# A change to a kernel

A Trainium2 kernel in Tile. Each change is traced through the code before it is run; then its result is given, and at the end why.

## The inputs

From the reference program:

~~~python
D_MODEL = 1024
BATCH = 1
SEQ = 512
DEPTH = 1
HEAD_DIM = 64
N_FOX_HEADS = 8
N_SB_HEADS = 8
FOX_WIDTH = N_FOX_HEADS * HEAD_DIM
SB_WIDTH = N_SB_HEADS * HEAD_DIM
IN_COLS = 3 * FOX_WIDTH + N_FOX_HEADS + 3 * SB_WIDTH + 2 * D_MODEL
D_FF = 2816
CONV_WIDTH = 3
Q_BLOCK = 128
LN_EPS = 1e-5
N_MOD = 6
DEEPNORM_ALPHA = (2.0 * DEPTH) ** 0.25
DEEPNORM_BETA = (8.0 * DEPTH) ** -0.25
ATTN_SCALE = HEAD_DIM ** -0.5
kernel_name = "fox_stickbreak_gated_hybrid_deepnorm_adaln"
_drawn_inputs = setup_inputs
def setup_inputs(seed: int = 0) -> dict:
    key = jax.random.key(seed)
    ks = jax.random.split(key, 17)
    f32 = jnp.float32
    d = D_MODEL
    nrm = lambda k, shape, s: jax.random.normal(k, shape, f32) * s
    return {
        "x": nrm(ks[0], (BATCH, SEQ, d), 1.0),
        "c": nrm(ks[1], (BATCH, d), 1.0),
        "w_ada": nrm(ks[2], (d, N_MOD * d), 0.1 * d ** -0.5),
        "b_ada": nrm(ks[3], (N_MOD * d,), 0.01),
        "w_in": nrm(ks[4], (d, IN_COLS), d ** -0.5),
        "b_forget": jnp.linspace(1.0, 5.0, N_FOX_HEADS, dtype=f32) + nrm(ks[5], (N_FOX_HEADS,), 0.1),
        "w_fox_proj": nrm(ks[6], (FOX_WIDTH, d), FOX_WIDTH ** -0.5),
        "w_sb_proj": nrm(ks[7], (SB_WIDTH, d), SB_WIDTH ** -0.5),
        "w_o": nrm(ks[8], (d, d), DEEPNORM_BETA * d ** -0.5),
        "ln1_g": 1.0 + nrm(ks[9], (d,), 0.02),
        "ln1_b": nrm(ks[10], (d,), 0.02),
        "w_up": nrm(ks[11], (d, 2 * D_FF), d ** -0.5),
        "conv_w": nrm(ks[12], (CONV_WIDTH, 2 * D_FF), CONV_WIDTH ** -0.5),
        "conv_b": nrm(ks[13], (2 * D_FF,), 0.01),
        "w_down": nrm(ks[14], (D_FF, d), DEEPNORM_BETA * D_FF ** -0.5),
        "ln2_g": 1.0 + nrm(ks[15], (d,), 0.02),
        "ln2_b": nrm(ks[16], (d,), 0.02),
    }
def setup_inputs(seed=0):
    import zlib
    import numpy as np
    out = dict(_drawn_inputs(seed))
    spreads = {}
    factors = {'b_ada': 6.635,
     'ln1_g': 2.728,
     'ln1_b': 2.798,
     'conv_b': 8.0,
     'ln2_g': 2.859,
     'ln2_b': 2.858}
    for name, (base, spread) in spreads.items():
        noise = np.random.default_rng([zlib.crc32(name.encode()), seed]).standard_normal(out[name].shape)
        drawn = base * np.exp(spread * noise) if base else spread * noise
        out[name] = __import__('jax').numpy.asarray(drawn.astype(out[name].dtype))
    for name, factor in factors.items():
        out[name] = (out[name] * factor).astype(out[name].dtype)
    return out
~~~

## The kernel

This version passes the check below. Parts that the changes do not touch are left out, as marked.

~~~python
from contextlib import ExitStack
import concourse.bass as bass
import concourse.tile as tile
from concourse import mybir
from concourse.masks import make_identity
from concourse._compat import with_exitstack
F32 = mybir.dt.float32
F32R = mybir.dt.float32r
BF16 = mybir.dt.bfloat16
AF = mybir.ActivationFunctionType
ALU = mybir.AluOpType
AX = mybir.AxisListType
PSUM = bass.MemoryType.PSUM
P = 128
T = 512
D = 1024
KT = D // P
NB = T // P
DFF = 2816
FT = DFF // P
FP = FT // 2
H = T // 2
NH = 8
ALPHA = 2.0 ** 0.25
EPS = 1e-5
NEG = -1.0e30
W1C = 904
NG = 5
PAIRS = [(1, p) for p in range(4)] + [(0, p) for p in range(4)]
TILES = [(c, p) for p in range(1, 8) for c in "qk"]
TILES += [("sb", j) for j in range(NG, KT)] + [("fox", j) for j in range(KT)]
NZ = 58
LOADS = 5
WBUFS = 3
AHEAD = 2
NSPLIT = 3
LATE = 8
ROWS = (3, 4)
EARLY = 2
GS = 7
SS = 10
GTILES = (3, 5, 7, 8, 12, 16, 20, 24)
WARM = 10
CUT = 5
FILL = (15, 18, 18), (11, 11, 11)
@with_exitstack
def layer_kernel(ctx: ExitStack, tc: tile.TileContext, out, xT, x, cT, crow, wa0, wa1, bcol, w1, wct, wv, bf,
                 wp, wo, lncol, lnrow, wup, cwb, wdp):
    nc = tc.nc
    ctx.enter_context(tc.manual_schedule(engines={nc.sync.engine}))
    V, S, G, PE = nc.vector, nc.scalar, nc.gpsimd, nc.tensor
    cons = ctx.enter_context(tc.tile_pool(name="cons", bufs=1))
    t13 = [tc.dram_tile([P, 1024], F32, name=f"t13_{p}") for p in range(FP)]
    wgt = [tc.dram_tile([P, 512], F32, name=f"wgt_{q}") for q in range(FP)]
    t24 = tc.dram_tile([P, 1024], F32, name="t24")
    grow = [tc.dram_tile([1, D], F32, name=f"grow{i}") for i in range(2)]
    st1 = ExitStack()
    stg = ctx.enter_context(tc.tile_pool(name="stg", bufs=1))
    pp = ctx.enter_context(tc.tile_pool(name="pp", bufs=8, space=PSUM))
    zp = ctx.enter_context(tc.tile_pool(name="zp", bufs=1))
    pre = st1.enter_context(tc.tile_pool(name="pre", bufs=1))
    st0 = ExitStack()
    early = st0.enter_context(tc.tile_pool(name="early", bufs=1))
    cnt = [0]
    def nm(s):
        cnt[0] += 1
        return f"{s}_{cnt[0]}"
    def bank():
        return pp.tile([P, 512], F32, name=nm("ps"), tag="ps")
    def paced(start, after):
        d = mybir.DependencyInfo(mybir.DependencyClass.Sync, mybir.DependencyReason.DATA)
        tc.add_manual_dep(start.ins, after.ins.name, d, reason="paced")
    def const(shape, dt, s):
        return cons.tile(shape, dt, name=s, tag=s)
    def fl(ap):
        return ap.bitcast(F32)
    def hi_of(o, i, scale=1.0):
        S.activation(o, i, AF.Copy, scale=scale)
    def lo_of(o, i, hi):
        state["read"] = V.tensor_tensor(o, i, fl(hi), ALU.subtract)
        return state["read"]
    def preset(shape, dt, s):
        return pre.tile(shape, dt, name=s, tag=s)
    cbc = preset([P, D], F32, "cbc")
    cbr = early.tile([1, D], F32, name="cbr", tag="cbr")
    nc.sync.dma_start(cbr, crow)
    cTs = const([P, KT], F32, "cTs")
    bcols = const([P, 6, KT], F32, "bcols")
    bcd = S.dma_start(bcols, bcol)
    warm = early.tile([P, 512], BF16, name="warm", tag="warm")
    V.memset(warm, 0.0)
    ident = const([P, P], F32, "ident")
    ones = const([P, P], F32, "ones")
    G.memset(ones, 1.0)
    sgt = const([P, 1], F32, "sgt")
    with tc.issue_after(bcd.ins):
        S.activation(sgt, ones[:, 0:1], AF.Sigmoid)
    make_identity(nc, ident)
    mska = preset([P, 512], F32, "mska")
    G.memset(mska, 0.0)
    tri = mska[:, 384:512]
    G.affine_select(tri, tri, pattern=[[-1, P]], compare_op=ALU.is_ge, fill=NEG, base=0, channel_multiplier=1)
    dg = preset([P, 512], F32, "dg")
    G.memset(dg[:, 0:384], 0.0)
    G.tensor_copy(dg[:, 384:512], ident)
    bfs = const([NH, 1], F32, "bfs")
    modc = const([P, 4, KT], F32, "modc")
    modr = const([P, 6, KT, 2], F32, "modr")
    gcol = const([P, 2, KT], F32, "gcol")
    def z(dt, s, shape=(P, 512)):
        return zp.tile(list(shape), dt, name=nm(s), tag="z", bufs=NZ)
    def mm3(ps, wh, wl, ah, al, first, last):
        PE.matmul(ps, wh, ah, start=first, stop=False)
        PE.matmul(ps, wh, al, start=False, stop=False)
        return PE.matmul(ps, wl, ah, start=False, stop=last)
    reads, held = [], []
    state = {"load": 0, "proc": 0}
    items, depth = [], [LOADS - 1]
    def add_item(src, proc, cols=1024):
        items.append([src, proc, cols, None, None])
        return len(items) - 1
    def weights(i, ahead=AHEAD):
        while state["load"] < min(len(items), i + depth[0]):
            it = items[state["load"]]
            if it[2] == 512:
                late = state.get("late")
                it[3] = late.tile([P, 512], F32, name=nm("rl"), tag="rl", bufs=4) if late else z(F32, "rs")
            else:
                it[3] = stg.tile([P, 1024], F32, name=nm("raw"), tag="raw", bufs=LOADS)
            c = 0
            for src in it[0] if isinstance(it[0], list) else [it[0]]:
                w = src.shape[-1]
                d = nc.sync.dma_start(it[3][:, c : c + w], src)
                c += w
                if depth[0] < LOADS and state["load"] >= depth[0]:
                    if reads[state["load"] - depth[0]] is None:
                        release()
                    paced(d, reads[state["load"] - depth[0]])
            if len(it) > 5:
                G.dma_start(it[3], it[5], accum_op=ALU.add)
            state["load"] += 1
            while state["proc"] <= state["load"] - depth[0]:
                process()
        while state["proc"] < min(len(items), i + 1 + ahead):
            process()
        return items[i][4]
    def release():
        while held:
            k = held.pop(0)
            with tc.issue_after(state["read"].ins):
                items[k][1](items[k][3])
            reads[k] = state["read"]
    def process():
# ... lines 154 to 159 left out
        if state["proc"] < EARLY:
            with tc.issue_after(state["k" if state["proc"] else "after"].ins):
                it[4] = it[1](it[3])
        else:
            it[4] = it[1](it[3])
        state["proc"] += 1
        reads.append(state["read"])
        release()
    def split_proc(r, cols=1024):
        h = stg.tile([P, 1024], F32R, name=nm("wh"), tag="wh", bufs=WBUFS)
        l = stg.tile([P, 1024], F32R, name=nm("wl"), tag="wl", bufs=WBUFS)
        state["hi"] = S.activation(h[:, 0:cols], r[:, 0:cols], AF.Copy)
        lo_of(l[:, 0:cols], r[:, 0:cols], h[:, 0:cols])
        return h, l
# ... lines 174 to 176 left out
    fpad = early.tile([P, KT, P], F32R, name="fpad", tag="fpad")
    G.memset(fl(fpad), 0.0)
    for e in range(2):
        c = slice(e * 512, (e + 1) * 512)
        PE.matmul(grp[e], ones[0:1, :], cbr[:, c], start=True, stop=True)
        S.activation(cbc[:, c], grp[e], AF.Copy)
    for n in range(WARM):
        PE.matmul(grp[5], warm[:, 0:P], warm, start=True, stop=True)
    def mod_sum(w, col, wt, c, e):
        o = modr[:, w, col, e : e + 1]
        state["read"] = V.scalar_tensor_tensor(wt[:, c], wt[:, c], 1.0, cbc[:, c], ALU.mult, ALU.mult, accum_out=o)
        return state["read"]
    def mod_col(w, col, wt):
        mod_sum(w, col, wt, slice(0, D), 0)
        b, o = bcols[:, w, col : col + 1], modc[:, w, col : col + 1]
        return V.tensor_tensor(o, modr[:, w, col, 0:1], b, ALU.add)
    def first_load(j):
        wa = [early.tile([P, D], F32, name=nm("wa"), tag="wa", bufs=5) for _ in range(2)]
        r = stg.tile([P, 1024], F32, name=nm("raw"), tag="raw", bufs=LOADS)
        xt = z(F32, "xt")
        if j == 0:
            for e in range(2):
                c = slice(e * 512, (e + 1) * 512)
                for q in range(2):
                    nc.sync.dma_start(wa[q][:, c], wa0[j, q][:, c])
            nc.sync.dma_start(r[:, 0:384], w1[j][:, 0:384])
            nc.sync.dma_start(xt, xT[j * P : (j + 1) * P, :])
            nc.sync.dma_start(r[:, 384:W1C], w1[j][:, 384:W1C])
        else:
            nc.sync.dma_start(wa[0], wa0[j, 0])
            if j == 1:
                nc.sync.dma_start(wa[1], wa0[j, 1])
            nc.sync.dma_start(r[:, 0:W1C], w1[j])
            if j > 1:
                nc.sync.dma_start(wa[1], wa0[j, 1])
            nc.sync.dma_start(xt, xT[j * P : (j + 1) * P, :])
            if j == 6:
                nc.sync.dma_start(cTs, cT)
                nc.sync.dma_start(bfs, bf)
        pend[j] = [wa, xt, r]
    def first_acc(j):
        wa = pend[j][0]
        if j == 0:
            for e in range(2):
                for q in range(2):
                    s = mod_sum(q, j, wa[q], slice(e * 512, (e + 1) * 512), e)
            with tc.issue_after(s.ins):
                for q in (1, 3, 4, 5):
                    V.tensor_scalar_add(bcols[:, q, :], bcols[:, q, :], 1.0)
            for q in range(2):
                raw = modr[:, q, j, :]
                state["modc"] = V.scalar_tensor_tensor(modc[:, q, j : j + 1], raw[:, 0:1], raw[:, 1:2], bcols[:, q, j : j + 1], ALU.add, ALU.add)
        else:
            mod_col(0, j, wa[0])
            state["modc"] = mod_col(1, j, wa[1])
    def first_split(j):
        r = pend[j][2]
        h = stg.tile([P, 1024], F32R, name=nm("wh"), tag="wh", bufs=WBUFS)
        l = stg.tile([P, 1024], F32R, name=nm("wl"), tag="wl", bufs=WBUFS)
        hi_of(h[:, 0:W1C if j else 384], r[:, 0:W1C if j else 384])
        pend[j][2:] = [h, l, r]
    def first_pad(j):
        h, l, r = pend[j][2:]
        if j == 0:
            hi_of(h[:, 384:W1C], r[:, 384:W1C])
            c = slice(384, W1C)
            lo_of(l[:, c], r[:, c], h[:, c])
        f = slice(W1C - NH, W1C)
        hi_of(fpad[:, j, 0:NH], r[:, f])
        lo_of(fpad[:, j, 64 : 64 + NH], r[:, f], h[:, f])
    def first_mod(j):
        wa, xt = pend[j][0:2]
# ... lines 249 to 251 left out
        if j:
# ... lines 253 to 257 left out
            with tc.issue_after(state["after"].ins):
                state["after"] = lo_of(b, xt, a)
        else:
            h, l, r = pend[j][2:]
            ts = V.tensor_scalar(xt, xt, sc, sh, ALU.mult, ALU.add)
            with tc.issue_after(ts.ins):
                ts = lo_of(l[:, 0:384], r[:, 0:384], h[:, 0:384])
# ... lines 265 to 270 left out
    def first_ops(j, g):
        h, l = pend[j][2:4]
        a, b = uh[j], ul[j]
        if g == 7:
            return [(fpad[:, j, :], a), (fpad[:, j, :], b)]
        c = slice(g * P, (g + 1) * P)
        return [(h[:, c], a), (l[:, c], a), (h[:, c], b)]
    def first_mm(j, gs):
        ops = [(g, n, m) for g in gs for n, m in enumerate(first_ops(j, g))]
        if j < KT - 1:
            ops.sort(key=lambda o: o[1] + 3 * (o[0] == 7))
        for g, n, (w, u) in ops:
            PE.matmul(grp[g], w, u, start=j == 0 and n == 0, stop=j == KT - 1 and n == (1 if g == 7 else 2))
    for j in range(2):
        first_load(j)
# ... lines 286 to 288 left out
    for j in range(KT):
# ... lines 290 to 300 left out
        if j < KT - 1:
            first_mm(j, range(5, 8))
        else:
            first_mm(j, (2, 0, 1, 7, 3, 4, 5, 6))
    st0.close()
    st2 = ExitStack()
    att = st2.enter_context(tc.tile_pool(name="att", bufs=1, reuse_waits="tile"))
    OFS = ((0, 0), (2, 0), (0, 128), (1, 0))
    SEG = (((0, 128), (128, 512)), ((0, 512),), ((0, 256),))
    ptc = [[att.tile([P, 512], F32R, name=f"ptc{i}{e}", tag=f"ptc{i}{e}") for e in range(2)] for i in range(2)]
# ... lines 311 to 313 left out
    s2t = [att.tile([P, 512], F32R, name=f"s2_{i}", tag=f"s2_{i}") for i in range(4)]
    m2t = [att.tile([P, 512], F32R, name=f"m2_{i}", tag=f"m2_{i}") for i in range(4)]
# ... lines 316 to 321 left out
    chi = att.tile([NH, 2, 512], F32R, name="chi", tag="chi")
    fq = [z(F32, "fq", (NH, 512)) for i in range(2)]
    def forget_evac():
        S.activation(fq[0], grp[7][64 : 64 + NH, :], AF.Copy)
        V.scalar_tensor_tensor(fq[1], grp[7][0:NH, :], bfs, fq[0], ALU.add, ALU.add)
    def forget(after):
        with tc.issue_after(after.ins):
# ... lines 329 to 331 left out
        V.scalar_tensor_tensor(fq[1], fq[1], 0.0, fq[0], ALU.min, ALU.subtract)
        V.tensor_tensor_scan(fq[0], ones[0:NH, 0:1].broadcast_to([NH, 512]), fq[1], 0.0, ALU.mult, ALU.add)
        hi_of(chi[:, 0, :], fq[0])
        lo_of(chi[:, 1, :], fq[0], chi[:, 0, :])
# ... lines 336 to 340 left out
    def decay_rows(h):
        n = slot_free(idx(0, h))
        if h < 4:
            G.memset(fl(m2t[n][64:68, :]), 1.0)
        G.dma_start(s2t[n][66:68, :], chi[h : h + 1, :, :])
        G.dma_start(m2t[n][64:66, :], chi[h : h + 1, :, :])
# ... lines 347 to 349 left out
    def slot_free(n):
        assert n < 4 or n - 4 in scored
        return n % 4
    def idx(br, h):
        return h if br == 1 else NH + h
    def q_evac(br, p, ps):
        for hh in range(2):
# ... lines 357 to 362 left out
            if br == 0:
                s2 = s2t[slot_free(idx(br, h))]
                hi_of(s2[0:64, :], ps[r, :], 0.125)
                d["s2"] = s2
            else:
                d["s2"] = s1
        for hh in range(2):
# ... lines 370 to 386 left out
    def v_evac(br, j, half, ps):
        vv = z(F32R, "vv")
        v3 = vv.rearrange("s (p q d) -> s p q d", q=4, d=64)
        p3 = ps[:, half * 256 : (half + 1) * 256].rearrange("s (p q d) -> s p q d", q=2, d=64)
        hi_of(v3[:, :, 0::3, :], p3)
        lo_of(v3[:, :, 1:3, :], p3, v3[:, :, 0::3, :])
        vt[(br, j, half)] = vv
    def v_part(br, h, j):
        o = ((h // 2) % 2) * 256 + (h % 2) * P
        return vt[(br, j, h // 4)][:, o : o + P]
    vbk, vfi = {}, []
    def v_proc(r):
        h, l = split_proc(r)
        items[vfi[0]].append(state["hi"])
        return h, l
    def vgroup(br, q, n):
# ... lines 403 to 409 left out
        for k, j in kj:
# ... lines 411 to 415 left out
            if k == KT - 1:
                for half in range(2):
                    v_evac(br, j, half, ps[j])
            yield 3
    def proj(n, after):
        ps = bank()
        h, l = weights(n)
        for k in range(KT):
            c = slice(k * P, (k + 1) * P)
            mm3(ps, h[:, c], l[:, c], uh[k], ul[k], k == 0, k == KT - 1)
            yield 3
        after(ps)
    def stage_a(br, h):
        d = hd[(br, h)]
        bk = [bank(), bank(), bank()]
        def scores(i):
            b, o = OFS[i]
            w = max(256, (i + 1) * P)
            tb = slice(i * P, (i + 1) * P)
            PE.matmul(bk[b][:, o : o + w], d["s1"][:, tb], d["m1"][:, 0:w], start=True, stop=False)
            PE.matmul(bk[b][:, o : o + w], d["s2"][:, tb], d["m2"][:, 0:w], start=False, stop=True)
# ... lines 437 to 439 left out
        if br == 0:
            sm = att.tile([P, 12], F32, name=nm("sm"), tag="sm", bufs=3)
            for i in (0, 2, 1, 3):
                b, o = OFS[i]
                c = slice(o, o + (i + 1) * P)
                n, m = pt[b][:, c], mska[:, (3 - i) * P : 512]
                V.tensor_tensor_reduce(n, bk[b][:, c], m, -1.0, -NEG, ALU.add, ALU.min, sm[:, i : i + 1])
                S.activation(n, n, AF.Exp, scale=-1.0, bias=sm[:, i : i + 1], accum_out=sm[:, 4 + i : 5 + i])
            V.reciprocal(sm[:, 8:12], sm[:, 4:8])
            for i in (0, 2, 1, 3):
                b, o = OFS[i]
                c = slice(o, o + (i + 1) * P)
                V.tensor_scalar_mul(pt[b][:, c], pt[b][:, c], sm[:, 8 + i : 9 + i])
        else:
            for b in (0, 2, 1):
                w = SEG[b][-1][1]
# ... lines 456 to 463 left out
        d["pt"] = pt
        scored.add(idx(br, h))
        if br == 0 and h + 4 < NH:
            decay_rows(h + 4)
        if br == 1 and h >= 4 and gated:
            decay_rows(h - 4)
    TRL = (((0, 0), (0, 1), (0, 2), (0, 3)), ((1, 1), (1, 2), (1, 3)), ((3, 3), (2, 2), (2, 3)))
    def stage_b(br, h):
# ... lines 472 to 475 left out
        for e, lst in enumerate(TRL):
            bk = bank()
            w = len(lst) * P
            for q, (j, i) in enumerate(lst):
                b, o = OFS[i]
                PE.transpose(bk[:, q * P : (q + 1) * P], pt[b][:, o + j * P : o + (j + 1) * P], ident)
            if e < 2:
                ph, pl, o = z(F32R, "ph"), z(F32R, "pl"), 0
            else:
                (ph, pl), o = ptc[n], 128
            hi_of(ph[:, o : o + w], bk[:, 0:w])
            lo_of(pl[:, o : o + w], bk[:, 0:w], ph[:, o : o + w])
            d["ph"].append(ph)
            d["pl"].append(pl)
    AVL = ((0, 0, 0, 0, 512), (1, 1, 0, 128, 384), (2, 2, 256, 256, 256), (3, 2, 0, 256, 256))
    yf, yh, yl = {}, {}, {}
    def stage_c(br, h):
        d = hd.pop((br, h))
        ps = bank()
        for a, src in enumerate((d["ph"], d["pl"])):
            for j, e, so, to, w in AVL:
                PE.matmul(ps[:, to : to + w], v_part(br, h, j), src[e][:, so : so + w], start=a == 0 and j == 0, stop=a == 1 and j == 3)
        p = (br, h // 2)
        if h % 2 == 0:
            yf[p] = z(F32, "yf")
        tmp = z(F32, "ytmp")
        a, b = (slice(0, 64), slice(64, 128)) if h % 2 == 0 else (slice(64, 128), slice(0, 64))
        S.activation(tmp[a, :], ps[b, :], AF.Copy)
        V.tensor_tensor(yf[p][a, :], ps[a, :], tmp[a, :], ALU.add)
        if h % 2 == 1:
            yh[p], yl[p] = z(F32R, "yh"), z(F32R, "yl")
            hi_of(yh[p], yf[p])
            lo_of(yl[p], yf[p], yh[p])
    gt = [None, None]
    def ada_proc(n):
        def f(r):
            mod_sum((4, 2, 3, 5)[n // 8], n % 8, r, slice(0, D), 0)
        f.late = n < 24
        return f
    def ada_done(n):
        weights(n, 0)
        release()
        yield 0
    def gate_rows(i, j0, j1):
        if gt[i] is None:
            gt[i] = cons.tile([P, D], F32, name=f"gt{i}", tag="gt")
        c, d = slice(j0 * P, j1 * P), gcol[:, i, j0:j1]
        V.tensor_tensor(d, modr[:, 4 + i, j0:j1, 0], bcols[:, 4 + i, j0:j1], ALU.add)
        G.dma_start(grow[i][:, c].rearrange("o (j p) -> (o p) j", p=P), d)
        G.dma_start(gt[i][:, c], grow[i][:, c].broadcast_to([P, (j1 - j0) * P]))
        yield 0
    sg, ma, wps = {}, {}, {}
    def gate_after(br, j):
        def f(ps):
            sg[(br, j)] = z(F32, "sg")
            S.activation(sg[(br, j)], ps, AF.Sigmoid)
        return f
    def bproj(br, j, n, after):
        ps = bank()
        h, l = weights(n)
        for q in range(4):
            c = slice(((j % 2) * 4 + q) * P, ((j % 2) * 4 + q + 1) * P)
            mm3(ps, h[:, c], l[:, c], yh[(br, q)], yl[(br, q)], q == 0, q == 3)
            yield 3
        m = sg.pop((br, j))
        V.tensor_tensor(m, ps, m, ALU.mult)
        after(m)
    woh, wol = [], []
    def wo_proc(r):
        V.tensor_tensor(r, r, gt[0], ALU.mult)
        h = [z(F32R, "woh") for _ in range(2)]
        l = [z(F32R, "wol") for _ in range(2)]
        for e in range(2):
            c = slice(e * 512, (e + 1) * 512)
            hi_of(h[e], r[:, c])
            lo_of(l[e], r[:, c], h[e])
        woh.append(h)
        wol.append(l)
    def wdc_proc(r):
        h = [z(F32R, "wdh") for _ in range(2)]
        l = [z(F32R, "wdl") for _ in range(2)]
        for e in range(2):
            c = slice(e * 512, (e + 1) * 512)
            state["last"] = S.activation(h[e], r[:, c], AF.Copy)
            lo_of(l[e], r[:, c], h[e])
        return h, l
    def split_cols(cols):
        def f(r):
            return split_proc(r, cols)
        return f
    stream, sums = [], []
    adas = [0]
    skip = [0]
    def add_ada(n=1):
        for _ in range(n):
            if skip[0]:
                skip[0] -= 1
            elif adas[0] < 24:
                add_item(wa1[adas[0]], ada_proc(adas[0]))
                adas[0] += 1
                if adas[0] == 8:
                    stream.append((ada_done, (len(items) - 1,)))
                    sums.append([len(stream) + 3, (0, 0, KT)])
    marks = {}
    seq = PAIRS
    def add_proj(n, after):
        stream.append((proj, (add_item(wct[TILES.index(n)], split_proc), after)))
        flush_sum(len(stream))
    def flush_sum(n):
        if sums and n >= sums[0][0]:
            stream.append((gate_rows, sums.pop(0)[1]))
    wpi = {}
    def add_bproj(br, j, after):
        if j % 2 == 0:
            wpi[br] = add_item(wp[br, j // 2], split_proc)
        stream.append((bproj, (br, j, wpi[br], after)))
    def add_pair(p):
        br, pr = seq[p]
        for c, ev in (("q", q_evac), ("k", k_evac)):
            if (c, p) in TILES:
                add_proj((c, p), lambda ps, ev=ev: ev(br, pr, ps))
                marks[(p, c)] = len(stream)
                add_ada(p > 1)
    def add_values(br, ada):
        for j in range(4):
            late = br == 0 and j == 2
            n = add_item(wv[br, j], v_proc if late else split_proc)
            if late:
                vfi.append(n)
            stream.append((vgroup, (br, j, n)))
            add_ada(ada)
    def add_gate(br, j):
        add_proj(("sb" if br == 1 else "fox", j), gate_after(br, j))
        add_ada()
    gb = list(range(NG, KT))
    add_pair(1)
    add_values(1, 1)
    marks["v1"] = len(stream)
    add_pair(2)
    add_gate(1, gb.pop(0))
    add_pair(3)
    add_gate(1, gb.pop(0))
    add_pair(4)
    marks["vf"] = len(stream) + 2
    add_values(0, 0)
    add_gate(1, gb.pop(0))
    add_pair(5)
    marks["y1"] = len(stream)
    bj = list(range(KT))
    for p, nb in (6, 3), (7, 5):
        add_pair(p)
# ... lines 627 to 630 left out
    def merge(j):
        def f(m):
            V.tensor_tensor(m, m, ma[j], ALU.add)
            a, b = z(F32R, "mh"), z(F32R, "ml")
            hi_of(a, m)
            lo_of(b, m, a)
            mh.append(a)
            ml.append(b)
        return f
    wos = [0]
    def add_wo():
        if wos[0] < KT:
            add_item(wo[wos[0]], wo_proc)
            wos[0] += 1
    for j in range(3):
        add_gate(0, j)
    marks["y0"] = len(stream)
    flush_sum(1 << 30)
    for j in range(KT):
# ... lines 650 to 656 left out
    while wos[0] < KT:
        add_wo()
    last_wo = len(items) - 1
    cur = {"n": 0, "g": None}
    lim = [0]
    def fill(n):
        while n > 0:
            if cur["g"] is None:
                if cur["n"] >= lim[0]:
                    return
                f, a = stream[cur["n"]]
                cur["g"] = f(*a)
            try:
                n -= next(cur["g"])
            except StopIteration:
                cur["g"] = None
                cur["n"] += 1
    def fill_to(mark):
        while cur["n"] < mark:
            fill(3)
# ... lines 677 to 692 left out
    for n, (b, h) in enumerate(heads):
# ... lines 694 to 712 left out
        if n == 15:
            lim[0] = len(stream)
        fill(f3)
    fill(1 << 30)
# ... lines 717 to 720 left out
    lnp = ctx.enter_context(tc.tile_pool(name="lnp", bufs=1))
    st3 = ExitStack()
    u2p = st3.enter_context(tc.tile_pool(name="u2p", bufs=1, reuse_waits="tile"))
    u2h = u2p.tile([P, KT, 512], F32R, name="u2h", tag="u2h")
    u2l = u2p.tile([P, KT, 512], F32R, name="u2l", tag="u2l")
    lnc = const([P, 2, KT], F32, "lnc")
    nc.sync.dma_start(lnc, lncol)
    gm = const([P, KT], F32, "gm")
    bm = const([P, KT], F32, "bm")
    V.tensor_tensor(modc[:, 2:4, :], modr[:, 2:4, :, 0], bcols[:, 2:4, :], ALU.add)
    V.scalar_tensor_tensor(gm, lnc[:, 0, :], -0.5, modc[:, 3, :], ALU.mult, ALU.mult)
    V.tensor_tensor(bm, lnc[:, 1, :], modc[:, 3, :], ALU.mult)
    V.tensor_tensor(bm, bm, modc[:, 2, :], ALU.add)
    epsc = const([P, 1], F32, "epsc")
    G.memset(epsc, EPS)
    def ln_stats(st):
        mv = cons.tile([P, 8], F32, name=nm("mv"), tag="mv", bufs=2)
        V.bn_aggr(mv[:, 0:2], st)
        v, s, y, t = mv[:, 2:3], mv[:, 3:4], mv[:, 4:5], mv[:, 5:6]
        S.activation(s, mv[:, 1:2], AF.Sqrt, bias=epsc)
        V.tensor_scalar_add(v, mv[:, 1:2], EPS)
        V.reciprocal(y, s)
        V.scalar_tensor_tensor(t, y, y, v, ALU.mult, ALU.mult)
        V.scalar_tensor_tensor(y, t, -3.0, y, ALU.add, ALU.mult)
        return mv[:, 0:1], y
    def ln_row(n):
        t = [z(F32, "lnr") for _ in range(2)]
        for e in range(2):
            nc.sync.dma_start(t[e], lnrow[n : n + 1, e * 512 : (e + 1) * 512].broadcast_to([P, 512]))
        if n % 2 == 0:
            for e in range(2):
                S.activation(t[e], t[e], AF.Copy, scale=-0.5 * ALPHA)
        else:
            for e in range(2):
                S.activation(t[e], t[e], AF.Copy, scale=ALPHA)
        return t
    cw = const([P, 2 * FT, 4], F32, "cw")
    nc.sync.dma_start(cw, cwb)
    x1 = []
    lnr = []
    o_st = {}
    def o_mm(i, ks):
        tb = slice(i * P, (i + 1) * P)
        if i not in o_st:
            xn = [z(F32, "xn") for _ in range(2)]
            for e in range(2):
                nc.sync.dma_start(xn[e], x[tb, e * 512 : (e + 1) * 512])
            o_st[i] = xn, [bank(), bank()]
        ps2 = o_st[i][1]
# ... lines 770 to 774 left out
    def o_norm(i):
        xn, ps2 = o_st.pop(i)
        st = cons.tile([P, 2, 6], F32, name=nm("st"), tag="st", bufs=2)
        for e in range(2):
            ps = ps2[e]
            V.scalar_tensor_tensor(xn[e], xn[e], ALPHA, ps, ALU.mult, ALU.add)
            V.bn_stats(st[:, e, :], xn[e])
        mu, rs = ln_stats(st)
        for e in range(2):
            V.tensor_scalar(xn[e], xn[e], mu, rs, ALU.subtract, ALU.mult)
        x1.append(xn)
    def o_turn(i):
# ... lines 787 to 793 left out
        for q in range(4):
            c = slice(q * P, (q + 1) * P)
            S.activation(ufs[0][:, c], pts[0][:, c], AF.Identity, bias=bm[:, q : q + 1], scale=gm[:, q : q + 1])
            V.tensor_scalar(ufs[1][:, c], pts[1][:, c], gm[:, q + 4 : q + 5], bm[:, q + 4 : q + 5], ALU.mult, ALU.add)
        for e in range(2):
            uf = ufs[e].rearrange("p (a b) -> p a b", b=P)
            hi_of(u2h[:, 4 * e : 4 * e + 4, tb], uf)
            lo_of(u2l[:, 4 * e : 4 * e + 4, tb], uf, u2h[:, 4 * e : 4 * e + 4, tb])
    def o_x1(i, e):
        if not lnr:
            lnr.extend([ln_row(0), ln_row(1)])
        V.tensor_tensor(x1[i][e], x1[i][e], lnr[0][e], ALU.mult)
        V.tensor_tensor(x1[i][e], x1[i][e], lnr[1][e], ALU.add)
    def raw_proc(r):
        return r
    def halves_proc(r):
        h, l = z(F32R, "wdh"), z(F32R, "wdl")
        hi_of(h, r[:, 0:512])
        lo_of(l, r[:, 0:512], h)
        return h, l
    def pair_proc(p):
        def f(r):
            b = items[pi[p][0]][4]
            if p > 1:
                g = z(F32, "wg")
                V.tensor_tensor(g, r[:, 0:512], gt[1][:, 512:1024], ALU.mult)
            V.tensor_tensor(r[:, 0:512], r[:, 0:512], b[:, 0:512], ALU.add)
            V.tensor_tensor(r[:, 512:1024], r[:, 512:1024], r[:, 0:512], ALU.add)
            w = wdc_proc(r)
            if p > 1:
                V.tensor_tensor(b[:, 0:512], b[:, 0:512], gt[1][:, 512:1024], ALU.mult)
            with tc.issue_after(state["last"].ins):
                S.dma_start(t13[p], b)
# ... lines 827 to 830 left out
    def last_sums(r):
        t1, t3, b22 = [items[k][4] for k in li[0:3]]
        g = z(F32, "wg")
        V.tensor_tensor(g, b22, gt[1][:, 512:1024], ALU.mult)
        V.tensor_tensor(b22, b22, t1, ALU.add)
        V.tensor_tensor(r, r, b22, ALU.add)
        V.tensor_tensor(t1, t1, gt[1][:, 512:1024], ALU.mult)
        with tc.issue_after(state["last"].ins):
            for d, t in ((t13[FP - 1][:, 512:1024], t3), (wgt[FP - 1], g), (t24[:, 0:512], b22), (t24[:, 512:1024], r), (t13[FP - 1][:, 0:512], t1)):
                G.dma_start(d, t)
    def scale_proc(dst):
        def f(r):
            V.tensor_tensor(r, r, gt[1][:, 512:1024], ALU.mult)
            G.dma_start(dst, r)
        return f
    wui, pi, wai, li = [], [[] for _ in range(FP)], {}, []
    def add_pair_items(p):
        pi[p].append(add_item(wdp[p][:, 0:1024], raw_proc))
        items[-1].append(wdp[p][:, 512:1536])
        pi[p].append(add_item(wdp[p][:, 0:512], halves_proc))
    def add_pair_sums(p):
        pi[p].append(add_item(wdp[p][:, 1024:2048], pair_proc(p)))
    for n in range(2 * FT):
        wui.append(add_item(wup[n], split_proc))
        if n in GTILES:
            k = GTILES.index(n)
            wai[(10, 28)[k // 4]] = add_item(wa1[(28, 24)[k // 4] + k % 4], ada_proc((28, 24)[k // 4] + k % 4))
        if n in (15, 19):
            p = (15, 19).index(n)
# ... lines 860 to 867 left out
        if n in (28, 31, 32, 35):
            k = (28, 31, 32, 35).index(n)
            w = wdp[FP - 1][:, k * 512 : (k + 1) * 512]
            li.append(add_item(w, last_sums if k == 3 else raw_proc, 512))
            if k < 2:
                items[-1].append(wdp[FP - 1][:, (k + 1) * 512 : (k + 2) * 512])
    zi, vi, xi, cli, wi = [], [], [], [], []
    def add_late():
        if len(cli) < LATE:
            cli.append(add_item(wgt[FP - LATE + len(cli)], halves_proc, 512))
    def add_two(n, src, p, end):
        ws = [src(q) for q in range(p, min(p + 2, end))]
        n.append(add_item(ws, split_cols(512 * len(ws))))
    for p in range(0, FP, 2):
        add_two(zi, lambda q: t13[q][:, 512:1024], p, FP)
# ... lines 883 to 895 left out
    def up_mm(ps, h, l, ts):
        for k in range(KT):
            c = slice(k * P, (k + 1) * P)
            m = mm3(ps[:, ts], h[:, c], l[:, c], u2h[:, k, ts], u2l[:, k, ts], k == 0, k == KT - 1)
        return m
# ... lines 901 to 912 left out
    for n in range(NSPLIT):
        wt = weights(wui[n], 1 if n + 1 < NSPLIT else 0)
        up_mm(bks[n], wt[0], wt[1], slice(0, 256))
        if n == NSPLIT - 2:
# ... lines 917 to 921 left out
    def halves(a):
        t = z(F32R, "hv")
        hi_of(t[:, lo], a)
        lo_of(t[:, hi], a, t[:, lo])
        return t
    def ready(p):
        ops[p][2] = [halves(ops[p][2][:, c]) for c in (lo, hi)]
    def blocks(e, o):
        g = z(F32, "sg1")
        if len(ops) % 2 == 0:
            s4s.append(z(F32, "sg4"))
        s4 = s4s[-1][:, lo if len(ops) % 2 == 0 else hi]
        ops.append([e, o, g, s4])
        V.tensor_tensor(g[:, lo], e[:, hi], e[:, lo], ALU.subtract)
        V.tensor_tensor(g[:, hi], o[:, lo], e[:, lo], ALU.subtract)
        V.tensor_tensor(e[:, lo], g[:, hi], e[:, hi], ALU.add)
        V.tensor_tensor(s4, e[:, lo], o[:, hi], ALU.subtract)
        yield
        fh, fo = z(F32R, "fh"), z(F32R, "fo")
        for d, t in ((lo, e), (hi, o)):
            hi_of(fh[:, d], t[:, lo])
            lo_of(fo[:, d], t[:, lo], fh[:, d])
        ops[-1] += [fh, fo]
        yield
        ops[-1][0:2] = [halves(e[:, hi]), halves(o[:, hi])]
        if len(ops) <= GS:
            ready(len(ops) - 1)
        if len(ops) <= SS:
            ops[-1][3] = halves(s4)
        yield
    def product(ps, ah, al, bh, bl, first, last, onto=False):
        PE.matmul(ps, ah, bh, start=first, stop=False, skip_group_check=onto)
        PE.matmul(ps, ah, bl, start=False, stop=False, skip_group_check=onto)
        return PE.matmul(ps, al, bh, start=False, stop=last, skip_group_check=onto)
    yz = []
    def early_products(p):
        if p == 0:
            yz.extend([[bank() for _ in range(2)] for _ in range(3)])
        h, l = weights(pi[p][2])
        b11 = items[pi[p][1]][4]
        fh, fo = ops[p].pop(4), ops[p].pop(4)
        e = ops[p][0]
        ends = p == 0, p == FP - 1
        for i in range(2):
            product(yz[2][i], e[:, top[i]], e[:, bot[i]], *b11, *ends)
        for a, rows in enumerate((top, bot)):
            for i in range(2):
                m = product(yz[a][i], fh[:, rows[i]], fo[:, rows[i]], h[a], l[a], *ends)
        ops[p][0] = None
        return m
    hc, lnr2 = [], []
    for n in range(2 * FT):
        if n < NSPLIT:
            h, l = items[wui[n]][4]
            ps = bks[n]
            up_mm(ps, h, l, slice(256, 512))
        else:
            ps = bank()
            h, l = weights(wui[n], min(LOADS - 1, wui[min(n + 2, 2 * FT - 1)] - wui[n]))
            up_mm(ps, h, l, slice(0, 512))
            if n % 2 == 0 and 6 <= n < 22:
                o_x1((n - 6) // 4, n // 2 % 2 == 0)
            if n >= 7 and n % 4 == 3:
                early_products((n - 7) // 4)
            if n in (10, 28):
                weights(wai[n], 0)
            if n in (11, 30):
                list(gate_rows(1, *((4, 8) if n == 11 else (0, 4))))
        if n == 24:
            for i in range(2):
                lnr2.append(lnp.tile([P, D], F32, name=f"ln2_{i}", tag=f"ln2_{i}"))
                nc.sync.dma_start(lnr2[i], lnrow[2 + i : 3 + i, :].broadcast_to([P, D]))
        if n == 28:
            S.activation(lnr2[0], lnr2[0], AF.Copy, scale=-0.5)
        if n in (30, 32):
            S.dma_start(out[(n - 30) * 64 : (n - 30) * 64 + P, :], lnr2[1])
        t = z(F32, "cv")
        hc.append(t)
        S.activation(t, ps, AF.Identity, bias=cw[:, n, 3:4], scale=cw[:, n, 2:3])
        V.scalar_tensor_tensor(t[:, 1:], ps[:, 0:511], cw[:, n, 1:2], t[:, 1:], ALU.mult, ALU.add)
        V.scalar_tensor_tensor(t[:, 2:], ps[:, 0:510], cw[:, n, 0:1], t[:, 2:], ALU.mult, ALU.add)
        if n > 3:
            next(work, None)
        if n % 2 == 1:
            g, v = hc
            hc = []
            S.activation(g, g, AF.Silu)
            V.tensor_tensor(g, g, v, ALU.mult)
            hs.append(g)
            if n % 4 == 3:
                work = blocks(*hs)
                hs = []
                if n < 2 * FT - 1:
                    next(work)
    st3.close()
    fin = ctx.enter_context(tc.tile_pool(name="fin", bufs=1, reuse_waits="tile"))
    def fine(s):
        return fin.tile([P, 512], F32, name=nm(s), tag="fz", bufs=10)
    state["late"] = fin
    r = x1
    g0, g1 = gt[1][:, 0:512], gt[1][:, 512:1024]
    def half(w, e):
        return [t[:, e * 512 : (e + 1) * 512] for t in w]
    def fold(i, e, t, src, op=ALU.add):
        V.tensor_tensor(t, src, (g0, g1)[e], ALU.mult)
        V.tensor_tensor(r[i][e], r[i][e], t, op)
    def stat_tile():
        return cons.tile([P, 3, 6], F32, name=nm("st"), tag="st3", bufs=2)
    def tail(i, st, pieces, eng):
        tb = slice(i * P, (i + 1) * P)
        mu, rs = ln_stats(st[:, 0 : len(pieces), :])
        for e, c0, c1 in pieces:
            c = slice(e * 512 + c0, e * 512 + c1)
            v = r[i][e][:, c0:c1]
            V.scalar_tensor_tensor(v, v, mu, lnr[0][:, c], ALU.subtract, ALU.mult)
        for e, c0, c1 in pieces:
            c = slice(e * 512 + c0, e * 512 + c1)
            v = r[i][e][:, c0:c1]
            V.scalar_tensor_tensor(v, v, rs, lnr[1][:, c], ALU.mult, ALU.add)
            eng.dma_start(out[tb, c], v)
    p1, u2, q1, u3, tm = [[fine(n) for _ in range(2)] for n in ("p1", "u2", "q1", "u3", "tm")]
    def phase(ps, idx, end, take, mark, fresh=True):
        for n, k in enumerate(idx):
            w = weights(k)
            for a, p in enumerate(range(2 * n, min(end, 2 * n + 2))):
                t = take(p)
                for i in range(2):
                    product(ps[i], t[:, top[i]], t[:, bot[i]], *half(w, a), fresh and p == 0, p == FP - 1, not fresh)
            mark(n)
    def g_part(c):
        def f(p):
            t = ops[p][2][c]
            ops[p][2][c] = None
            return t
        return f
    def z_mark(n):
        if n < 2:
            next(work)
            next(work, None)
        if n == 2:
            early_products(FP - 1)
# ... lines 1063 to 1072 left out
    def v_mark(n):
        for p in range(max(SS, 2 * n), min(FP, 2 * n + 2)):
            ops[p][3] = halves(ops[p][3])
        if n in (0, 1):
            for a, b, c in zip((u3, q1)[n], (u2, u3)[n], (Z, Z2)[n]):
                V.tensor_tensor(a, b, c, ALU.add)
        if n in (2, 3):
            fold(n - 2, 0, q1[n - 2], q1[n - 2])
        if n in (4, 5):
            fold(n - 4, 1, u3[n - 4], u3[n - 4], ALU.subtract)
    def first_rows(i):
        st = stat_tile()
        for e in range(2):
            V.bn_stats(st[:, e, :], r[i][e])
        tb = slice(i * P, (i + 1) * P)
        mu, rs = ln_stats(st[:, 0:2, :])
        for e in range(2):
            c, v = slice(e * 512, (e + 1) * 512), r[i][e]
            V.scalar_tensor_tensor(v, v, mu, lnr[0][:, c], ALU.subtract, ALU.mult)
            S.activation(v, v, AF.Copy, scale=rs)
            G.dma_start(out[tb, c], v, accum_op=ALU.add)
    def x_mark(n):
        if n in ROWS:
            i = ROWS.index(n)
            V.tensor_tensor(r[i][1], r[i][1], W1[i], ALU.subtract)
            first_rows(i)
    Y, Z2, P1 = yz
    lnr = lnr2
    Z = [bank() for _ in range(2)]
# ... lines 1102 to 1105 left out
    sts = [cons.tile([P, 3, 6], F32, name=nm("st"), tag="st4", bufs=2) for _ in range(2)]
    def w_mark(n):
        if n == 0:
            for i in range(2):
                fold(2 + i, 0, p1[i], P1[i])
                V.bn_stats(sts[i][:, 0, :], r[2 + i][0])
    for n, k in enumerate(wi):
        w = weights(k)
        for a, p in enumerate(range(2 * n, min(FP - LATE, 2 * n + 2))):
            t = ops[p][3]
            for i in range(2):
                product(W1[i], t[:, top[i]], t[:, bot[i]], *half(w, a), False, i == 1 and p == FP - LATE - 1, True)
        w_mark(n)
    wc = [weights(k) for k in cli]
    V.tensor_tensor(r[3][1], r[3][1], W1[1], ALU.subtract)
    for i in range(2):
        pieces = [(1, 0, 512)] if i == 0 else [(1, 0, 256), (1, 256, 512)]
        for n, (e, c0, c1) in enumerate(pieces):
            ps = bank()[:, 0 : c1 - c0] if i else W1[0]
            for q in range(LATE):
                t = ops[FP - LATE + q][3]
                product(ps, t[:, top[i]], t[:, bot[i]], wc[q][0][:, c0:c1], wc[q][1][:, c0:c1], i == 1 and q == 0, q == LATE - 1, i == 0)
            v = r[2 + i][e][:, c0:c1]
            V.tensor_tensor(v, v, ps, ALU.subtract)
            V.bn_stats(sts[i][:, n + 1, :], v)
        tail(2 + i, sts[i], [(0, 0, 512)] + pieces, nc.sync)
def _pack(inputs):
    import numpy as np
    a = {k: np.ascontiguousarray(v) for k, v in inputs.items()}
    c = np.ascontiguousarray
    w_in, w_ada = a["w_in"], a["w_ada"]
    r = {}
    r["xT"] = c(a["x"][0].T)
    r["x"] = a["x"][0]
    r["cT"] = c(a["c"][0].reshape(KT, P).T)
    r["crow"] = a["c"]
    wt = c(w_ada.T).reshape(6, KT, P, D)
    r["wa0"] = c(wt[0:2].transpose(1, 0, 2, 3))
    r["wa1"] = c(wt[2:6].reshape(32, P, D))
    bm = a["b_ada"].reshape(6, KT, P)
    r["bcol"] = c(bm[[0, 1, 3, 4, 2, 5]].transpose(2, 0, 1))
    def col(kind, n):
        if kind in ("sb", "fox"):
            return (4104 if kind == "sb" else 3080) + n * P
        br, p = PAIRS[n]
        return 1544 * br + 512 * "qkv".index(kind) + p * P
    first = [w_in[:, s : s + P] for s in [col("q", 0), col("k", 0)] + [col("sb", j) for j in range(NG)]]
    cols = np.concatenate(first + [w_in[:, 1536:1544]], axis=1)
    r["w1"] = c(cols.reshape(KT, P, W1C))
    wv = np.stack([w_in[:, 1024:1536], w_in[:, 2568:3080]])
    r["wv"] = c(wv.reshape(2, 4, 2, P, 512).transpose(0, 1, 3, 2, 4).reshape(2, 4, P, D))
    starts = [col(*t) for t in TILES]
    r["wct"] = c(np.stack([w_in[:, s : s + P].reshape(KT, P, P).transpose(1, 0, 2).reshape(P, D) for s in starts]))
    r["bf"] = c(a["b_forget"].reshape(NH, 1))
    wpj = np.stack([a["w_fox_proj"], a["w_sb_proj"]]).reshape(2, 4, P, 4, 2, P)
    r["wp"] = c(wpj.transpose(0, 3, 2, 4, 1, 5).reshape(2, 4, P, D))
    r["wo"] = c(a["w_o"].reshape(KT, P, D))
    r["lncol"] = c(np.stack([a["ln1_g"].reshape(KT, P), a["ln1_b"].reshape(KT, P)]).transpose(2, 0, 1))
    r["lnrow"] = c(np.stack([a["ln1_g"], a["ln1_b"], a["ln2_g"], a["ln2_b"]]))
    wu = a["w_up"].reshape(KT, P, 2, FT, P)
    r["wup"] = c(wu.transpose(3, 2, 1, 0, 4).reshape(2 * FT, P, D))
    cwb = np.concatenate([a["conv_w"], a["conv_b"][None]], axis=0).reshape(4, 2, FT, P)
    r["cwb"] = c(cwb.transpose(3, 2, 1, 0).reshape(P, 2 * FT, 4))
    wd = a["w_down"].reshape(FP, 2, P, 2, 512)
    b11, b12, b21, b22 = [wd[:, m, :, n] for m in range(2) for n in range(2)]
    r["wdp"] = c(np.concatenate([b11, b12, b22, b21], axis=2))
    return r
_NAMES = ["xT", "x", "cT", "crow", "wa0", "wa1", "bcol", "w1", "wct", "wv", "bf", "wp", "wo", "lncol", "lnrow",
          "wup", "cwb", "wdp"]
def kernel(**inputs):
    import concourse.bacc as _bacc
    import concourse.tile as _tile
    from concourse.bass_utils import run_bass_kernel_spmd as _run
    nc = _bacc.Bacc("TRN2", target_bir_lowering=False, num_devices=1)
    packed = _pack(inputs)
    arrays, args = {}, []
    for n in _NAMES:
        v = packed[n]
        arrays[f"in_{n}"] = v
        args.append(nc.dram_tensor(f"in_{n}", v.shape, mybir.dt.from_np(v.dtype), kind="ExternalInput").ap())
    o = nc.dram_tensor("out_0", (T, D), F32, kind="ExternalOutput").ap()
    with _tile.TileContext(nc) as tc:
        layer_kernel(tc, o, *args)
    r = _run(nc, [arrays], core_ids=[0])
    return r.results[0]["out_0"].reshape(1, T, D)
~~~

## The check

Each version is built for the chip and then run in the instruction-level simulator with its race detector on. The run must end, and the outputs must be finite and agree with the reference within bounds. A version can fail by a data race, a semaphore race, a deadlock, NaN or inf, wrong values, a read of memory that it has not written, or a refusal by the build. The simulator fills memory that was never written with NaN and refuses most reads of bytes that still belong to an earlier tile. Tile gives a tile its slot at its first write; tiles of one tag take their slots in the order in which the code first writes them, while other ready work may be reordered; a deadlock over slots is found when the kernel is built. The race detector takes semaphore waits and drains, with what follows from them, as order. Queue order serves between TensorE's matmuls and transposes, except in the row-tile case below; on another engine it does not order a compute instruction's write after an earlier compute instruction's read, whatever the distance. It also counts as data races, when nothing orders them, two engines on one PSUM bank and 32-partition quadrant, reads included; two matmuls from different row tiles of one tiling mode into one bank and quadrant; and two Pool instructions in which different Q7 cores both read or both write the same 16 partitions, the cores being counted from each operand's start partition. A wait on an engine's compute instruction covers its earlier compute instructions. Most reads of SBUF or PSUM bytes last written under another tensor's name are refused, padding included.

## Change 1, to the kernel above

~~~diff
--- before.py
+++ after.py
@@ -44,7 +44,7 @@
 CUT = 5
 FILL = (15, 18, 18), (11, 11, 11)
 @with_exitstack
-def layer_kernel(ctx: ExitStack, tc: tile.TileContext, out, xT, x, cT, crow, wa0, wa1, bcol, w1, wct, wv, bf,
+def layer_kernel(ctx: ExitStack, tc: tile.TileContext, out, xT, x, crow, wa0, wa1, bcol, w1, wct, wv, bf,
                  wp, wo, lncol, lnrow, wup, cwb, wdp):
     nc = tc.nc
     ctx.enter_context(tc.manual_schedule(engines={nc.sync.engine}))
@@ -84,7 +84,6 @@
     cbc = preset([P, D], F32, "cbc")
     cbr = early.tile([1, D], F32, name="cbr", tag="cbr")
     nc.sync.dma_start(cbr, crow)
-    cTs = const([P, KT], F32, "cTs")
     bcols = const([P, 6, KT], F32, "bcols")
     bcd = S.dma_start(bcols, bcol)
     warm = early.tile([P, 512], BF16, name="warm", tag="warm")
@@ -106,7 +105,8 @@
     bfs = const([NH, 1], F32, "bfs")
     modc = const([P, 4, KT], F32, "modc")
     modr = const([P, 6, KT, 2], F32, "modr")
-    gcol = const([P, 2, KT], F32, "gcol")
+    gcol, growt = [const([P, 32], F32, s) for s in ("gcol", "growt")]
+    G.memset(gcol, 0.0)
     def z(dt, s, shape=(P, 512)):
         return zp.tile(list(shape), dt, name=nm(s), tag="z", bufs=NZ)
     def mm3(ps, wh, wl, ah, al, first, last):
@@ -211,7 +211,6 @@
                 nc.sync.dma_start(wa[1], wa0[j, 1])
             nc.sync.dma_start(xt, xT[j * P : (j + 1) * P, :])
             if j == 6:
-                nc.sync.dma_start(cTs, cT)
                 nc.sync.dma_start(bfs, bf)
         pend[j] = [wa, xt, r]
     def first_acc(j):
@@ -516,13 +515,18 @@
         weights(n, 0)
         release()
         yield 0
-    def gate_rows(i, j0, j1):
+    def gate_rows(n, eng):
+        i, j0, j1 = ((0, 0, KT), (1, 4, KT), (1, 0, 4))[n]
         if gt[i] is None:
             gt[i] = cons.tile([P, D], F32, name=f"gt{i}", tag="gt")
-        c, d = slice(j0 * P, j1 * P), gcol[:, i, j0:j1]
-        V.tensor_tensor(d, modr[:, 4 + i, j0:j1, 0], bcols[:, 4 + i, j0:j1], ALU.add)
-        G.dma_start(grow[i][:, c].rearrange("o (j p) -> (o p) j", p=P), d)
-        G.dma_start(gt[i][:, c], grow[i][:, c].broadcast_to([P, (j1 - j0) * P]))
+        c, d, t = slice(j0 * P, j1 * P), gcol, growt
+        V.tensor_tensor(d[:, 0 : j1 - j0], modr[:, 4 + i, j0:j1, 0], bcols[:, 4 + i, j0:j1], ALU.add)
+        V.transpose(t, d)
+        row = grow[i][:, c].rearrange("o (j b s) -> (o j) b s", b=4, s=32)
+        for b in range(4):
+            eng.dma_start(row[:, b, :], t[32 * b : 32 * b + j1 - j0, :])
+        yield 0
+        eng.dma_start(gt[i][:, c], grow[i][:, c].broadcast_to([P, (j1 - j0) * P]))
         yield 0
     sg, ma, wps = {}, {}, {}
     def gate_after(br, j):
@@ -575,7 +579,7 @@
                 adas[0] += 1
                 if adas[0] == 8:
                     stream.append((ada_done, (len(items) - 1,)))
-                    sums.append([len(stream) + 3, (0, 0, KT)])
+                    sums.append([len(stream) + 3, (0, G)])
     marks = {}
     seq = PAIRS
     def add_proj(n, after):
@@ -985,8 +989,11 @@
                 early_products((n - 7) // 4)
             if n in (10, 28):
                 weights(wai[n], 0)
-            if n in (11, 30):
-                list(gate_rows(1, *((4, 8) if n == 11 else (0, 4))))
+            if n in (10, 30):
+                rows = gate_rows(1 + n // 30, S)
+                next(rows)
+            if n in (11, 32):
+                next(rows)
         if n == 24:
             for i in range(2):
                 lnr2.append(lnp.tile([P, D], F32, name=f"ln2_{i}", tag=f"ln2_{i}"))
@@ -1137,7 +1144,6 @@
     r = {}
     r["xT"] = c(a["x"][0].T)
     r["x"] = a["x"][0]
-    r["cT"] = c(a["c"][0].reshape(KT, P).T)
     r["crow"] = a["c"]
     wt = c(w_ada.T).reshape(6, KT, P, D)
     r["wa0"] = c(wt[0:2].transpose(1, 0, 2, 3))
@@ -1170,7 +1176,7 @@
     b11, b12, b21, b22 = [wd[:, m, :, n] for m in range(2) for n in range(2)]
     r["wdp"] = c(np.concatenate([b11, b12, b22, b21], axis=2))
     return r
-_NAMES = ["xT", "x", "cT", "crow", "wa0", "wa1", "bcol", "w1", "wct", "wv", "bf", "wp", "wo", "lncol", "lnrow",
+_NAMES = ["xT", "x", "crow", "wa0", "wa1", "bcol", "w1", "wct", "wv", "bf", "wp", "wo", "lncol", "lnrow",
           "wup", "cwb", "wdp"]
 def kernel(**inputs):
     import concourse.bacc as _bacc
~~~

### Trace

1. The diff in order.
   - The `layer_kernel` signature, `_pack` and `_NAMES` lose `cT`.
   - The const tile `cTs` and its sync DMA at `j == 6` are removed; `bfs` keeps its DMA.
   - `gcol` goes from [P, 2, KT] to [P, 32]. `growt` [P, 32] is new in `cons`, and `G.memset(gcol, 0.0)` is new.
   - `gate_rows(n, eng)` takes a table index and an issuing engine. It writes `gcol` columns from 0, runs `V.transpose(t, d)`, stores four DMAs into `grow[i]`, yields, broadcasts into `gt[i]`, and yields.
   - `sums` carries `(0, G)`.
   - In the up loop, the first part runs at n = 10 and 30 on S, the second at n = 11 and 32.

2. Arguments. `args` is built from `_NAMES` and passed by position. Both lists now read xT, x, crow, wa0, wa1, bcol and so on, so no input is shifted. No printed line still names `cTs` or `cT`. The removed DMA had no paced dependency and nothing printed waits on it, so the sync queue loses only one load.

3. Is the index mapping right? The table is `((0, 0, KT), (1, 4, KT), (1, 0, 4))`. At n = 10, `1 + 10 // 30` = 1 gives (1, 4, 8). At n = 30, `1 + 1` = 2 gives (1, 0, 4). The old calls were (1, 4, 8) and (1, 0, 4), and the stream's 0 gives (0, 0, 8). All three agree.

4. Is the data layout right? The Trainium skill's page on VectorE says its transpose works on independent 32x32 blocks. On [128, 32] there are four blocks, one per group of 32 partitions: t[32b + j, s] = d[32b + s, j].
   - First trip, J = 8, b = 0: `t[0:8, :]` has row j holding partitions 0..31 of column j. `row[:, 0, :]` is positions 128j + s. Entry (j, s) therefore receives d[s, j], the gate for column j*128 + s.
   - Middle, b = 2: `t[64:72, :]` goes to positions 128j + 64 + s, which is partition 64 + s.
   - Last, b = 3: `t[96:104, :]` goes to 128j + 96 + s.
   - For index 1, c = 512:1024 and J = 4: `t[32b:32b+4]` fills 512 + 128j + 32b + s from modr column 4 + j.
   The four stores cover each element of the slice once, and shapes are [J, 32] on both sides. This equals the old column store.

5. Is anything unwritten read by the transpose? It reads all 32 columns. `G.memset(gcol, 0.0)` writes them under that name first; columns 0:8 are then overwritten. In the J = 4 calls, columns 4:8 hold old finite values, and they land in t rows 32b+4 to 32b+7, which are not stored. Input and output are F32, in SBUF, both starting at partition 0. Uninitialised bytes are ruled out.

6. Are the summands written before the add? At n = 10, `weights(wai[n], 0)` stands above the new `if n in (10, 30)`. `wai[10]` is the last of the GTILES items k = 0..3, `ada_proc(28..31)`: (4,2,3,5)[3] = 5 and columns 4..7, e = 0. The add reads `modr[:, 5, 4:8, 0]`. For n = 30, `weights(wai[28], 0)` at n = 28 has processed 24..27, which give columns 0..3. For index 0, `ada_done` calls `weights(n, 0)` on the eighth ada item earlier in the stream, giving row 4. Moving the first part from 11 to 10 is therefore covered.

7. Generator protocol. In `fill`, `n -= next(cur["g"])` subtracts 0, so the loop goes straight on to the second part, then to StopIteration; nothing falls between the halves. In the up loop, n = 10 runs to the first yield, n = 11 runs the broadcast and stops at the second yield. `rows` is rebound at 30, then advanced at 32. No `next` reaches an exhausted generator.

8. Does a reader of `gt[1]` now come ahead of its write? The columns 512:1024 broadcast stays at n = 11, where it was. The 0:512 broadcast slides from 30 to 32. Its printed reader is `g0` in `fold`, run after the loop ends at n = 43; `pair_proc` (as printed), `scale_proc` and `last_sums` read only 512:1024. Parts of `pair_proc` and `z_mark` are left out, so they are not judged. The later write costs no printed reader anything.

9. Slots. `gt[0]` and `gt[1]` share tag "gt" with one buffer. The `tile()` call moves to n = 10, but a slot comes at first write, the DMA at n = 11. `gt[0]`'s readers are the `wo_proc` calls, before the up loop. The S DMA then waits only on earlier work, so no cycle forms. The S stores wait on the V transpose, which waits on mod sums whose loads come from the sync queue; none of those wait on the S DMAs that they feed.

10. Ordering. V writes `gcol`, then V reads it: Tile tracks both tiles and emits the semaphore that a same-engine read-after-write needs. Four DMAs read `growt`; the next transpose overwrites it, a tracked write-after-read. The broadcast reads `grow[i]`, a `dram_tile`, after four stores on the same issuing engine. The Trainium skill's DMA page says one queue does not order a DMA that reads what an earlier one wrote, so completion waits are needed; all five accesses are tracked on `grow[i]`, and each store overlaps the broadcast's range, so waits on all four follow. Indices 1 and 2 use disjoint halves of `grow[1]`. On Pool, the memset of `gcol` starts at partition 0 like its neighbours and writes a tile that no other Pool instruction touches.

11. Legality of the DMAs. They are plain F32 copies without cast or accumulate, so S may issue them. Source partitions come from dim 0, starts 0, 32, 64, 96, and the DRAM last dimension is 32 contiguous elements. The SBUF source steps one row per partition.

12. Space in the up phase, bytes per partition. zp is 58 x 2048 = 118784. stg is 5 x 4096 + 6 x 4096 = 45056. lnp is 8192, u2p is 32768. Together 204800. The printed cons tiles before, padded to 32: cTs 32, bcols 192, ident 512, ones 512, sgt 32, bfs 32, modc 128, modr 384, gcol 64, gt 4096, lnc 64, gm 32, bm 32, epsc 32, mv 64, cw 704, st 128, st3 192, st4 192: 7424. Total 212224. The change adds 128 + 128 - 64 - 32 = 160, giving 212384 against about 212,800 (about 208 KiB). That leaves about 400 bytes, provided that the left-out lines hold no large further const. The early phase, 163840 + 8192 + 29696 + 7584 = 209312, also fits. The attention phase cannot be totalled.

13. Weighing. No printed line yields a fault. The riskiest new access is the broadcast read of `grow[i]` after four interleaved stores from the S queue; tracking on the DRAM tile `grow[i]` closes it, with the layout of step 4 giving the same row as before. The remaining doubt is the narrow space margin. The forecast is that the version passes.

Verdict before the run: it passes the check (chance of passing: 85 in 100).

### Result

The version passed the check.

## Why change 1 passed

A near version read memory that it had not written, or went out of bounds:

~~~text
RuntimeError: Attempt to read data for sbuf tensor gt1_4478 (id: 681) accessed memory that's potentially conflicting with
  - gt0_1484 (line 521, id: 250)
~~~

From that version to this one:

~~~diff
--- before.py
+++ after.py
@@ -990,8 +990,8 @@
             if n in (10, 28):
                 weights(wai[n], 0)
-            if n in (11, 30):
+            if n in (10, 30):
                 rows = gate_rows(1 + n // 30, S)
                 next(rows)
-            if n in (13, 32):
+            if n in (11, 32):
                 next(rows)
         if n == 24:
~~~

The delicate place is the broadcast into `gt[1][:, 512:1024]`. `gate_rows` is now split by a `yield`, so the store runs at n = 10 and the broadcast only at the next `next(rows)`. `gt[0]` and `gt[1]` share `tag="gt"` in `cons`, a pool with one buffer. Until that broadcast is issued, the bytes still belong to `gt0`.

The line that keeps it right is `if n in (11, 32):`. The first broadcast stays at n = 11, as in the kernel before the change. The unsplit `list(gate_rows(...))` protected the readers there.

The near version had `if n in (13, 32):`. Its message names a read of `gt1_4478` that conflicts with `gt0_1484`. A reader of `gt[1]` was therefore issued before the broadcast, and no later write in the code could order it. The message does not name the reader. It is likely `pair_proc(p)` for p > 1 or `scale_proc`, both reading columns 512:1024. They run inside `weights`, which processes items ahead, and at n = 13 `weights(wui[13], ...)` stands above `next(rows)`. The items' exact places are partly left out.

The deciding rule comes from the check and the message: a tile owns its slot from its first write, and most reads of bytes that still belong to another tile are refused.

On a chip. No chip run of this version is shown, and a pass in the simulator leaves that open.

The trace in hindsight. The forecast was right. Step 8 decided it: "The columns 512:1024 broadcast stays at n = 11, where it was", and it lists readers of 512:1024. It did not locate the first of those readers, so how small the slack was stayed unseen; the near version shows that n = 13 is too late. Step 13 instead named the `grow[i]` read as riskiest.

The recounted totals of step 12 hold: 204800, 7424, 212384 and a margin of about 400 bytes. The pass settles the space doubt, and the unjudged left-out parts of `pair_proc` and `z_mark` as far as the simulator goes.

To carry over. When a write to a tile that shares a single-buffer tag is split from its preparation and placed at a later trip, find the first reader in code order, including readers run ahead by a prefetch call such as `weights`, and check that the write is issued before it.
